# A change to a kernel

A Trainium2 kernel in Tile. Each change is traced through the code before it is run; then its result is given, and at the end why.

## The inputs

From the reference program:

~~~python
D_MODEL = 1024
BATCH = 1
SEQ = 512
DEPTH = 1
HEAD_DIM = 64
N_HEADS_FOX = 8
N_HEADS_DSA = 8
N_IDX_HEADS = 8
IDX_DIM = 64
TOPK_MAX = 256
Q_BLOCK = 128
N_BUCKETS = 32
MAX_DISTANCE = 128
D_FF = 2816
EPS = 1e-6
NEG_INF = -1e30
FOX_W = N_HEADS_FOX * HEAD_DIM
DSA_W = N_HEADS_DSA * HEAD_DIM
IDX_Q_W = N_IDX_HEADS * IDX_DIM
IN_SPLITS = (FOX_W, FOX_W, FOX_W, N_HEADS_FOX,
             DSA_W, HEAD_DIM, HEAD_DIM,
             IDX_Q_W, IDX_DIM, N_IDX_HEADS,
             D_MODEL, D_MODEL)
IN_WIDTH = 3 * FOX_W + N_HEADS_FOX + DSA_W + 2 * HEAD_DIM + IDX_Q_W + IDX_DIM + N_IDX_HEADS + 2 * D_MODEL
kernel_name = "hybrid_fox_dsa_macaron_gated"
_drawn_inputs = setup_inputs
def setup_inputs(seed: int = 0) -> dict:
    key = jax.random.key(seed)
    ks = jax.random.split(key, 24)
    f32 = jnp.float32
    def dense(k, fan_in, fan_out):
        return jax.random.normal(k, (fan_in, fan_out), f32) * fan_in ** -0.5
    def gain(k, n):
        return 1.0 + 0.02 * jax.random.normal(k, (n,), f32)
    return {
        "x": jax.random.normal(ks[0], (BATCH, SEQ, D_MODEL), f32),
        "ffn1_norm": gain(ks[1], D_MODEL),
        "ffn1_w_gate": dense(ks[2], D_MODEL, D_FF),
        "ffn1_w_up": dense(ks[3], D_MODEL, D_FF),
        "ffn1_w_down": dense(ks[4], D_FF, D_MODEL),
        "mix_norm": gain(ks[5], D_MODEL),
        "w_in": dense(ks[6], D_MODEL, IN_WIDTH),
        "b_forget": 1.0 + 0.1 * jax.random.normal(ks[7], (N_HEADS_FOX,), f32),
        "fox_q_norm": gain(ks[8], HEAD_DIM),
        "fox_k_norm": gain(ks[9], HEAD_DIM),
        "dsa_q_norm": gain(ks[10], HEAD_DIM),
        "dsa_k_norm": gain(ks[11], HEAD_DIM),
        "rel_bias": 0.5 * jax.random.normal(ks[12], (N_BUCKETS, N_HEADS_DSA), f32),
        "w_branch_a": dense(ks[13], FOX_W, D_MODEL),
        "w_branch_b": dense(ks[14], DSA_W, D_MODEL),
        "w_out": dense(ks[15], D_MODEL, D_MODEL),
        "ffn2_norm": gain(ks[16], D_MODEL),
        "ffn2_w_gate": dense(ks[17], D_MODEL, D_FF),
        "ffn2_w_up": dense(ks[18], D_MODEL, D_FF),
        "ffn2_w_down": dense(ks[19], D_FF, D_MODEL),
    }
def setup_inputs(seed=0):
    import zlib
    import numpy as np
    out = dict(_drawn_inputs(seed))
    spreads = {}
    factors = {'ffn1_norm': 4.753,
     'mix_norm': 4.041,
     'b_forget': 4.808,
     'fox_q_norm': 8.0,
     'fox_k_norm': 8.0,
     'dsa_q_norm': 8.0,
     'dsa_k_norm': 8.0,
     'ffn2_norm': 7.522,
     'rel_bias': 3.072}
    for name, (base, spread) in spreads.items():
        noise = np.random.default_rng([zlib.crc32(name.encode()), seed]).standard_normal(out[name].shape)
        drawn = base * np.exp(spread * noise) if base else spread * noise
        out[name] = __import__('jax').numpy.asarray(drawn.astype(out[name].dtype))
    for name, factor in factors.items():
        out[name] = (out[name] * factor).astype(out[name].dtype)
    return out
~~~

## The kernel

This version passes the check below. Parts that the changes do not touch are left out, as marked.

~~~python
from contextlib import ExitStack, nullcontext
from itertools import chain, cycle
import numpy as np
import concourse.bass as bass
import concourse.tile as tile
from concourse import mybir
from concourse.masks import make_identity
from concourse._compat import with_exitstack
F32 = mybir.dt.float32
F32R = mybir.dt.float32r
AF = mybir.ActivationFunctionType
OP = mybir.AluOpType
AX = mybir.AxisListType
PSUM = bass.MemoryType.PSUM
P = 128
T = 512
NT = T // P
D = 1024
KD = D // P
DFF = 2816
KF = DFF // P
FILL = (2.1, 2.3, 2.0, 2.0, 1.7, 1.7, 1.7, 1.7, 2.0, 2.0, 1.4, 1.5, 1.2, 1.2, 1.9, 2.3)
FILL_LAST = 0.8
FILL_IX = 0.5
TOPK_PRE, TOPK_BEAT = 1.3, 1
W_COLS, W_AT = 1088, 8
EARLY_GATES = 4
MM = 0.64
WARM = 9
H = 8
DH = 64
TOPK = 128
EPS = 1e-6
BIG = 1e30
S_W = 208
GA = ("g_ffn1", "g_mix", "g_ffn2")
GROUPS = ((0, 8), (8, 16), (16, 22))
PLAIN = {1: 6, 2: 0}
HT = T // 2
HK = KD // 2
@with_exitstack
def tile_hybrid_layer(ctx: ExitStack, tc: tile.TileContext, a: dict):
    nc = tc.nc
    V, S, G, PE = nc.vector, nc.scalar, nc.gpsimd, nc.tensor
    ctx.enter_context(tc.manual_schedule(engines={mybir.EngineType.PE}))
    const = ctx.enter_context(tc.tile_pool(name="const", bufs=1))
    xpool = ctx.enter_context(tc.tile_pool(name="xpool", bufs=1))
    wpool = ctx.enter_context(tc.tile_pool(name="wpool", bufs=3))
    tmp = ctx.enter_context(tc.tile_pool(name="tmp", bufs=6))
    small = ctx.enter_context(tc.tile_pool(name="small", bufs=4))
    psum = ctx.enter_context(tc.tile_pool(name="psum", bufs=1, space=PSUM))
    def acc_tile(name):
        return psum.tile([P, T], F32, tag="acc", bufs=3, name=name)
    def tmp_tile(name):
        return tmp.tile([P, T], F32, tag="t", name=name)
    ones = const.tile([P, P], F32, name="ones")
    G.memset(ones, 1.0)
    idle = psum.tile([P, T], F32, tag="pt", bufs=2, name="idle")
    for _ in range(WARM):
        PE.matmul(idle[:, 0:P], ones, ones, start=True, stop=True)
    ident = const.tile([P, P], F32, name="ident")
    make_identity(nc, ident)
    trin = const.tile([P, P], F32, name="trin")
# ... lines 64 to 66 left out
    cpos = const.tile([P, P], F32, name="cpos")
# ... lines 68 to 70 left out
    nhalf = const.tile([P, 8], F32, name="nhalf")
    G.memset(nhalf, -0.5)
    gains = const.tile([P, 3, KD], F32, name="gains")
    x = [const.tile([P, T], F32, name=f"x{d}") for d in range(KD)]
    hg = const.tile([P, 4], F32, name="hg")
    bf = const.tile([P, H], F32, name="bf")
    xh, xl = [None] * KD, [None] * KD
    def stream(i, dtype, name):
        return xpool.tile([P, 2 * T], dtype, tag=f"X{i}", name=name)
    ssq = [None]
    lo_eng, added = [V], []
    first = None
    raw_tags = cycle(("ra", "rb", "rc"))
    def raw_tile(tag):
        return wpool.tile([P, 1024], F32, tag=tag, bufs=1, name=tag)
    def split_w(raw, f=1024, at=0):
        wh, wl = (wpool.tile([P, W_COLS], F32R, tag=nm, name=nm)[:, at:at + 1024] for nm in ("wh", "wl"))
        S.copy(wh[:, :f], raw[:, :f])
        V.tensor_sub(wl[:, :f], raw[:, :f], wh[:, :f].bitcast(F32))
        return wh, wl
    def load_w(src, n, m, raw=None, at=0, by_dma=False):
        f = n * m
        if raw is None:
            raw = raw_tile(next(raw_tags))
        wh, wl = (wpool.tile([P, W_COLS], F32R, tag=nm, name=nm)[:, at:at + 1024] for nm in ("wh", "wl"))
        with tc.high_priority(offset=1 if first else 30):
            nc.sync.dma_start(raw[:, :f].rearrange("p (n m) -> p n m", n=n), src)
            S.copy(wh[:, :f], raw[:, :f])
            if by_dma:
                S.mul(wl[:, :f], wh[:, :f].bitcast(F32), -1.0)
                added.append(G.dma_start(wl[:, :f].rearrange("p (n m) -> p n m", n=n), src, accum_op=OP.add))
            else:
                lo_eng[0].tensor_sub(wl[:, :f], raw[:, :f], wh[:, :f].bitcast(F32))
        return (wh[:, :f].rearrange("p (n m) -> p n m", n=n),
                wl[:, :f].rearrange("p (n m) -> p n m", n=n))
    def mm3(out, lh, ll, rh, rl, start, stop, **more):
        PE.matmul(out, lh, rh, start=start, stop=False, **more)
        PE.matmul(out, lh, rl, start=False, stop=False, **more)
        PE.matmul(out, ll, rh, start=False, stop=stop, **more)
    def prep(d, gi):
        g = gains[:, gi, d:d + 1]
        if d % 2 == 0:
            for i, (part, nm) in enumerate(((xh, "xh"), (xl, "xl"))):
                t = stream(HK * i + d // 2, F32R, nm)
                part[d], part[d + 1] = t[:, :T], t[:, T:]
        S.mul(xh[d], x[d], g)
        V.scalar_tensor_tensor(xl[d], x[d], g, xh[d].bitcast(F32), op0=OP.mult, op1=OP.subtract)
    def square(d, pool=None):
        sq = (tmp.tile([P, T], F32, tag="ssq", bufs=1, name="ssq") if d == 0 else
              pool.tile([P, T], F32, name=f"sq{d}") if pool else tmp_tile("sq"))
        S.activation(sq, x[d], AF.Square)
        return sq
    def add_square(d, sq=None):
        sq = sq or square(d)
        if d == 0:
            ssq[0] = sq
        else:
            V.tensor_add(ssq[0], ssq[0], sq)
    def norm_stats():
        ps = psum.tile([P, T], F32, tag="pt", bufs=2, name="ps_ssq")
        for t in range(NT):
            PE.matmul(ps[:, t:t + 1], ssq[0][:, t * P:(t + 1) * P], ones[:, 0:1], start=True, stop=True)
        v = small.tile([P, NT], F32, tag="v", name="v")
        V.tensor_scalar(v, ps[:, 0:NT], 1.0 / D, EPS, op0=OP.mult, op1=OP.add)
        r = small.tile([P, NT], F32, tag="rstd", bufs=2, name="rstd")
        G.tensor_tensor(r, v, nhalf[:, 0:NT], op=OP.pow)
        yield r
        pb = psum.tile([P, T], F32, tag="pt", bufs=2, name="ps_rb")
        for t in range(NT):
            PE.transpose(pb[:, t * P:(t + 1) * P], r[:, t:t + 1].to_broadcast([P, P]), ident)
        rb = tmp.tile([P, T], F32, tag="rb", bufs=1, name="rb")
        V.tensor_copy(rb, pb)
        yield rb
    def split_to(parts, src, behind=None):
        h, l = parts
        S.copy(h, src)
        with tc.issue_after(behind.ins) if behind else nullcontext():
            V.tensor_sub(l, src, h.bitcast(F32))
    def fm_product(w, name, midway={}, ps=None):
        ps = acc_tile(name) if ps is None else ps
        for k in range(KD):
            mm3(ps, w[0][:, k], w[1][:, k], xh[k], xl[k], k == 0, k == KD - 1)
            if k in midway:
                midway[k]()
        return ps
    def merge_in(d, ps, neg, lows, parts):
        k, g = d % HK, gains[:, 2, d:d + 1]
        lo, hi = slice(0, HT), slice(HT, T)
        cast = done = None
        def behind(ins):
            return tc.issue_after(ins.ins) if ins else nullcontext()
        def scaled(h, l, cols):
            with behind(cast):
                S.mul(h, x[d][:, cols], g)
            with behind(done):
                V.scalar_tensor_tensor(l, x[d][:, cols], g, h.bitcast(F32), op0=OP.mult, op1=OP.subtract)
        if d < HK:
            V.tensor_add(x[d], ps, x[d])
            xn, ta = tmp_tile("xn"), tmp_tile("ta")
            S.mul(xn[:, hi], x[d][:, hi], g)
            scaled(*parts["b1"], lo)
            V.scalar_tensor_tensor(ta[:, lo], x[d][:, lo], g, xn[:, hi], op0=OP.mult, op1=OP.subtract)
            lows[k] = xn, ta
            add_square(d)
            return None
        (xn, ta), tb = lows[k], tmp_tile("tb")
        V.tensor_add(x[d][:, hi], ps[:, hi], x[d][:, hi])
        first = V.scalar_tensor_tensor(tb[:, lo], x[d][:, hi], neg, ta[:, lo], op0=OP.mult, op1=OP.subtract)
        with behind(first):
            V.tensor_add(x[d][:, lo], ps[:, lo], x[d][:, lo])
        h, l = parts["tb"]
        cast = S.copy(h[:, lo], tb[:, lo])
        V.scalar_tensor_tensor(ta[:, hi], x[d][:, hi], g, xn[:, hi], op0=OP.mult, op1=OP.subtract)
        done = V.tensor_sub(l[:, lo], tb[:, lo], h[:, lo].bitcast(F32))
        with behind(done):
            V.scalar_tensor_tensor(tb[:, hi], x[d][:, lo], neg, tb[:, lo], op0=OP.mult, op1=OP.subtract)
        split_to(parts["ta"], ta, done)
        split_to([z[:, hi] for z in parts["tb"]], tb[:, hi], done)
        scaled(*parts["b2"], slice(0, T))
        with behind(cast):
            sq = square(d)
        with behind(done):
            add_square(d, sq)
        return done
    def halves(pool):
        pool.tile([P, 8], F32, name="pad")
        return {nm: [pool.tile([P, HK * cols], F32R, name=nm + i).rearrange("p (k t) -> p k t", k=HK) for i in "hl"]
                for nm, cols in (("b1", HT), ("tb", T), ("ta", T), ("b2", T))}
    def ffn(n, nxt, parts=lambda d: [slice(0, T)], ops=None, behind=None):
        wg, wu, wp, wd = (a.get(f"w_{nm}{n}") for nm in ("gate", "up", "pair", "down"))
        merged = ops is not None
        plains = PLAIN[n]
        with ExitStack() as ffn_ctx:
            ap = ffn_ctx.enter_context(tc.tile_pool(name=f"ffn{n}", bufs=1))
            act = {}
            if merged:
                ap.tile([P, 56], F32, name="pad")
            else:
                ops = halves(ffn_ctx.enter_context(tc.tile_pool(name=f"halves{n}", bufs=1)))
            def part(nm, k):
                return [t[:, k] for t in ops[nm]]
            def act_tiles(f):
                q, lo = f // 2, next(lo for lo, hi in GROUPS if lo <= f < hi)
                j = q - lo // 2
                if q not in act:
                    act[q] = ([ap.tile([P, 2 * T], F32R, tag=f"a{j}{i}", name=f"a{i}") for i in "hl"]
                              if j < 3 else [stream(6 + i, F32R, "ax") for i in range(2)])
                return [t[:, f % 2 * T:f % 2 * T + T] for t in act[q]]
            def split_act(f, u, late):
                h, l = act_tiles(f)
                S.copy(h, u)
                if late:
                    S.mul(l, h.bitcast(F32), -1.0)
                    G.dma_start(l, u, accum_op=OP.add)
                else:
                    V.tensor_sub(l, u, h.bitcast(F32))
            def activate(f, pg, pu, rb):
                g = tmp_tile("g")
                V.tensor_mul(g, pg, rb)
                S.activation(g, g, AF.Silu)
                u = tmp_tile("u")
                V.tensor_mul(u, pu, rb)
                V.tensor_mul(u, u, g)
                split_act(f, u, 1 < f < plains)
            def combine(k):
                xn = ap.tile([P, 2 * T], F32, tag="rd", name="xn")
                lo, hi = xn[:, :T], xn[:, T:]
                for dst, d in ((lo, k), (hi, k + HK)):
                    V.scalar_tensor_tensor(dst, x[d], gains[:, 0, d:d + 1], rbs[0], op0=OP.mult, op1=OP.mult)
                split_to(part("b1", k), lo[:, :HT])
                yield
                ta, tb = tmp_tile("ta"), tmp_tile("tb")
                V.tensor_sub(ta[:, :HT], lo[:, :HT], lo[:, HT:])
                V.scalar_tensor_tensor(tb[:, :HT], ta[:, :HT], -1.0, hi[:, HT:], op0=OP.mult, op1=OP.subtract)
                V.tensor_sub(ta[:, HT:], hi[:, HT:], lo[:, HT:])
                V.scalar_tensor_tensor(tb[:, HT:], tb[:, :HT], -1.0, hi[:, :HT], op0=OP.mult, op1=OP.subtract)
                split_to(part("tb", k), tb)
# ... lines 248 to 250 left out
                yield
            def moving(nm, half):
                sl = slice(half * HT, half * HT + HT)
                return [t if nm == "b1" else t[:, :, sl] for t in ops[nm]]
# ... lines 255 to 260 left out
                def __init__(self, raw, loads, split, run, frees=""):
                    self.raw, self.loads, self.split, self.run, self.frees = raw, loads, split, run, frees
            free = {"ra", "rb", "rc", "re"} | ({"rd"} if merged else set())
            def plain(src, f, run):
                raw = {}
                def split():
                    return [t[:, :f * P].rearrange("p (n m) -> p n m", n=f) for t in split_w(raw["a"][0], f * P)]
                return Step(raw, [("a", f, src)], split, run, "a")
            pg = [None]
            def run_gate(f):
                def run(w):
                    spare = psum.tile([P, T], F32, tag="s", bufs=2, name="pg2") if (n, f) == (1, 2) else None
                    pg[0] = fm_product(w, "pg", ps=spare)
                return run
            def run_up(f):
                def run(w):
                    if f == 1:
                        pu = fm_product(w, "pu", mid, psum.tile([P, T], F32, tag="s", bufs=2, name="pu1"))
                        activate(0, *pair0, held[0])
                        rbs.append(held[0])
                    else:
                        pu = fm_product(w, "pu")
                    if f == 0:
                        pair0.extend((pg[0], pu))
                    else:
                        activate(f, pg[0], pu, rbs[0])
                return run
            def pair_steps(q, last):
                t, raw = {}, {}
                def view(ps):
                    return ps.rearrange("p (m t) -> p m t", m=2)
                def product(bank, w, b, start):
                    wh, wl = (z.rearrange("p (m k c) -> p m k c", m=2, k=HK) for z in w)
                    for m in range(2):
                        for k in range(HK):
                            mm3(bank[:, m * HT:(m + 1) * HT], wh[:, m, k], wl[:, m, k], b[0][:, k], b[1][:, k],
                                start and m == 0 and k == 0, m == 1 and k == HK - 1, skip_group_check=not start)
                def finish(f, gu):
                    if merged:
                        V.tensor_mul(gu[:, 0], gu[:, 0], held[0])
                    S.activation(gu[:, 0], gu[:, 0], AF.Silu)
                    V.tensor_mul(gu[:, 1], gu[:, 1], gu[:, 0])
                    split_act(f, gu[:, 1], not last)
                def gu_tile():
                    return stream(2 + next(gu_at), F32, "gu").rearrange("p (m t) -> p m t", m=2)
                def split_a():
                    t["s1"] = stream(0, F32, "s1")
                    V.tensor_add(t["s1"], raw["c"][0], raw["d"][0])
                    return split_w(raw["a"][0])
                def split_s2():
                    t["s2"] = stream(1, F32, "s2")
                    V.tensor_add(t["s2"], t["s1"], raw["a"][0])
                    w = split_w(t["s2"])
                    if merged:
                        G.dma_start(t["s2"], load["b"][2], accum_op=OP.add)
                    return w
                def split_s1():
                    with tc.issue_after(behind.ins) if merged and q == 0 else nullcontext():
                        return split_w(t["s1"])
                def split_s3():
                    V.tensor_add(raw["c"][0], raw["c"][0], raw["a"][0])
                    return split_w(raw["c"][0])
                def split_s4():
                    if merged:
                        return split_w(t["s2"])
                    V.tensor_add(t["s2"], t["s2"], raw["b"][0])
                    return split_w(t["s2"])
                def run_a(w):
                    t["A"] = acc_tile("pA")
                    product(t["A"], w, moving("b1", 0), True)
                    t["c1"] = tmp_tile("c1")
                    S.copy(t["c1"], t["A"])
                def run_s2(w):
                    t["B"] = acc_tile("pB")
                    product(t["B"], w, moving("tb", 0), True)
                    if merged and q == 0:
                        next(stats)
                    t["u2"] = tmp_tile("u2")
                    V.tensor_add(t["u2"], t["B"], t["c1"])
                def run_s1(w):
                    t["C"] = acc_tile("pC")
                    product(t["C"], w, moving("ta", 0), True)
                def run_s3(w):
                    product(t["B"], w, moving("ta", 1), False)
                    if merged and q == 0:
                        held.append(next(stats))
                        rbs.append(ap.tile([P, T], F32, name="rbh"))
                        S.mul(rbs[0], held[0], 0.5)
                    u3 = tmp_tile("u3")
                    V.tensor_add(u3, t["B"], t["c1"])
                    t["gu1"], t["gu2"] = gu_tile(), gu_tile()
                    V.scalar_tensor_tensor(t["gu2"][:, :, HT:], view(t["C"]), -1.0, view(u3), op0=OP.mult, op1=OP.subtract)
                def run_b(w):
                    product(t["A"], w, moving("b2", 0), False)
                    S.copy(t["gu1"][:, :, :HT], view(t["A"]))
                def run_d(w):
                    product(t["B"], w, moving("tb", 1), False)
                    V.scalar_tensor_tensor(t["gu2"][:, :, :HT], view(t["B"]), -1.0, view(t["c1"]), op0=OP.mult, op1=OP.subtract)
                    finish(2 * q + 1, t["gu2"])
                def run_s4(w):
                    product(t["C"], w, moving("b2", 1), False)
                    V.tensor_add(t["gu1"][:, :, HT:], view(t["C"]), view(t["u2"]))
                    finish(2 * q, t["gu1"])
                load = {z: (z, 0, wp[q - plains // 2, i]) for i, z in enumerate("abcd")}
                return [Step(raw, [load["c"], load["d"], load["a"]], split_a, run_a),
                        Step(raw, [], split_s2, run_s2),
                        Step(raw, [load["b"]], split_s1, run_s1),
                        Step(raw, [], split_s3, run_s3, "ac"),
                        Step(raw, [], lambda: split_w(raw["b"][0]), run_b, "b" if merged else ""),
                        Step(raw, [], lambda: split_w(raw["d"][0]), run_d, "d"),
                        Step(raw, [], split_s4, run_s4, "" if merged else "b")]
            def run_down(d, lo, hi, open_downs):
                order = [k for k in range(hi - lo - 2)] + [hi - lo - 1, hi - lo - 2]
                end = hi == KF
                def products(w, ps, ks, cols):
                    for k in ks:
                        h, l = act_tiles(lo + k)
                        mm3(ps, w[0][:, k], w[1][:, k], h[:, cols], l[:, cols], k == order[0], k == order[-1])
                def update(d, ps, cols):
                    if merged:
                        yd = tmp_tile("yd")[:, cols]
                        V.tensor_mul(yd, ps, rbs[0][:, cols])
                        V.tensor_add(x[d][:, cols], x[d][:, cols], yd)
                    else:
                        V.scalar_tensor_tensor(x[d][:, cols], ps, 0.5, x[d][:, cols], op0=OP.mult, op1=OP.add)
                    if end:
                        nxt(d, cols)
                def run(w):
                    if d < 2:
                        ps = acc_tile("pd")
                        products(w, ps, order[:-2], slice(0, T))
                        open_downs.append((d, w, ps))
                        if d == 1:
                            for e, w, ps in open_downs:
                                products(w, ps, order[-2:], slice(0, T))
                                update(e, ps, slice(0, T))
                        return
                    for cols in parts(d) if end else [slice(0, T)]:
                        ps = acc_tile("pd")[:, cols]
                        products(w, ps, order, cols)
                        update(d, ps, cols)
                return run
            steps = []
            gu_at = cycle(range(4))
            for lo, hi in GROUPS:
                for f in range(lo, min(hi, plains)):
                    if f or not first:
                        steps += [plain(wg[f], KD, run_gate(f)), plain(wu[f], KD, run_up(f))]
                for q in range(max(lo, plains) // 2, hi // 2):
                    steps += pair_steps(q, 2 * q + 2 == hi)
                open_downs = []
                steps += [plain(wd[d][:, lo:hi], hi - lo, run_down(d, lo, hi, open_downs)) for d in range(KD)]
                steps[1 - KD].ahead = 2
            if first:
                pg[0], pu = acc_tile("pg"), acc_tile("pu")
                for k in range(KD):
                    for ps, w in zip((pg[0], pu), first):
                        PE.matmul(ps, w[k][0], xh[k], start=k == 0, stop=False)
                        PE.matmul(ps, w[k][1], xh[k], start=False, stop=False)
                        PE.matmul(ps, w[k][0], xl[k], start=False, stop=k == KD - 1)
                first.clear()
                pair0.extend((pg[0], pu))
            queue = [(i, ld) for i, st in enumerate(steps) for ld in st.loads]
            ws, used = {}, [*(next(raw_tags) for _ in range(3)), "rd", "re"] if merged else []
            def load():
                i, (key, f, src) = queue.pop(0)
                tag = max(sorted(free), key=lambda z: used[::-1].index(z) if z in used else len(used))
                free.remove(tag)
                used.append(tag)
                t = ap.tile([P, 1024], F32, tag=tag, name=tag) if tag in ("rd", "re") else raw_tile(tag)
                steps[i].raw[key] = t, tag
                nc.sync.dma_start(t[:, :f * P].rearrange("p (n m) -> p n m", n=f) if f else t, src)
            def look_ahead(i):
                for j in range(i, min(i + steps[i].ahead, len(steps))):
                    if j not in ws:
                        while queue and queue[0][0] <= j:
                            load()
                        ws[j] = steps[j].split()
                        free.update(steps[j].raw[z][1] for z in steps[j].frees)
                while queue and queue[0][0] <= i + 6 and free:
                    load()
            for i, st in enumerate(steps):
                look_ahead(i)
                st.run(ws[i])
                if rbs and combos:
                    for _ in range(2):
                        if next(combos, "end") == "end":
                            combos = None
                            free.add("rd")
                            break
    first = [[], []]
    with tc.tile_pool(name="begin", bufs=1) as bp, tc.manual_schedule(
            engines={mybir.EngineType.SP, mybir.EngineType.Activation, mybir.EngineType.DVE}):
        squares = []
        S.dma_start(x[0], a["x"][:, 0, :])
        for d in range(KD):
            for dst, src, at in zip(first, ("w_gate1", "w_up1"), ({0: (0, 2), 2: (2, 8)}, {1: (0, 4), 4: (4, 8)})):
                if d in at:
                    lo, hi = at[d]
                    w = load_w(a[src][0][:, lo:hi], hi - lo, P, bp.tile([P, 1024], F32, name=f"raw{d}"))
                    dst += [(w[0][:, k], w[1][:, k]) for k in range(hi - lo)]
            if d:
                nc.sync.dma_start(x[d], a["x"][:, d, :])
            else:
                nc.sync.dma_start(gains, a["gains"])
            prep(d, 0)
            if d > 3:
                squares.append(square(d - 4, bp))
        squares += [square(d, bp) for d in range(4, KD)]
        for d in range(KD):
            add_square(d, squares[d])
    nc.sync.dma_start(hg, a["hgain"])
    nc.sync.dma_start(bf, a["bforget"])
    gq = const.tile([P, 2], F32, name="gq")
    V.tensor_scalar(gq, hg[:, 0:2], -0.125, None, op0=OP.mult)
    ffn(1, lambda d, cols: (prep(d, 1), add_square(d)))
    with ExitStack() as merge_ctx, ExitStack() as mix_ctx, ExitStack() as att_ctx:
        mp = mix_ctx.enter_context(tc.tile_pool(name="mix", bufs=1))
        at = att_ctx.enter_context(tc.tile_pool(name="att", bufs=1))
        lo_eng[0] = G
        norm = norm_stats()
        rt = rb = None
        tn, fv, iq, pA, ga, gb = {}, {}, [], [], [], []
        sg = at.tile([P, NT, S_W - 128], F32, name="sg")
        sd = [at.tile([P, NT, 2, DH], F32, tag="cb", bufs=2, name="sd") for _ in range(2)]
        dkh = at.tile([P, T], F32R, name="dkh")
        dkl = at.tile([P, T], F32R, name="dkl")
        dvv = at.tile([P, NT, P], F32R, name="dvv")
        cum = at.tile([P, NT, H], F32, name="cum")
        ncum = at.tile([P, NT, H], F32, name="ncum")
        dram = att_ctx.enter_context(tc.tile_pool(name="dram", bufs=1, space=bass.MemoryType.DRAM))
        cum_rows = dram.tile([H, T], F32, name="cum_rows")
        wi = at.tile([P, NT, H], F32, name="wi")
        sc = [None] + [at.tile([P, P * (i + 1)], F32, name=f"sc{i}") for i in range(1, NT)]
        marks = []
        def mark(ins, late):
            marks.append((prod.total + late, ins))
        def evac_split(ps, g, hi, lo):
            S.mul(hi, ps, g)
            mark(V.scalar_tensor_tensor(lo, ps, g, hi.bitcast(F32), op0=OP.mult, op1=OP.subtract), 1.0)
        def qk_scale(src, nh):
            sq = tmp_tile("sqh")
            S.activation(sq[:, :nh * DH], src, AF.Square)
            ss = small.tile([P, 8], F32, tag="ss", name="ss")
            V.tensor_reduce(ss[:, :nh], sq[:, :nh * DH].rearrange("p (h d) -> p h d", d=DH), axis=AX.X, op=OP.add)
            ins = V.tensor_scalar(ss[:, :nh], ss[:, :nh], 1.0 / DH, EPS, op0=OP.mult, op1=OP.add)
            mark(ins, 3.5)
            r = small.tile([P, 8], F32, tag="rh", name="rh")
            G.tensor_tensor(r[:, :nh], ss[:, :nh], nhalf[:, :nh], op=OP.pow)
            return r
        def transposed(cols, name):
            ps = psum.tile([P, T], F32, tag="pt", bufs=2, name=name)
            for t in range(NT):
                PE.transpose(ps[:, t * P:(t + 1) * P], cols(t), ident)
            return ps
        def stack_split(ps, nm):
            out = []
            for hf in range(2):
                own, oth = sides(hf)
                st = at.tile([P, T], F32R, tag=nm[hf], bufs=2, name="st")
                S.copy(st[own], ps[own])
                V.tensor_sub(st[oth], ps[own], st[own].bitcast(F32))
                out.append(st)
            return out
        def sides(hf):
            return slice(hf * DH, hf * DH + DH), slice(DH - hf * DH, P - hf * DH)
        def split_own(ps, g, own, hi, lo):
            S.mul(hi, ps[own], g[own])
            mark(V.scalar_tensor_tensor(lo, ps[own], g[own], hi.bitcast(F32), op0=OP.mult, op1=OP.subtract), 1.0)
        def stack_mm(out, st, k, i, n):
            b = slice(i * P, (i + 1) * P)
            PE.matmul(out[:, :n], st[:, b], k[0][:, :n], start=True, stop=False)
            PE.matmul(out[:, :n], st[:, b], k[1][:, :n], start=False, stop=True)
        def fm_proj(w, moving, kn, done):
            def run():
                ps = acc_tile("ps_f")
                wh, wl = w()
                for k in range(kn):
                    mm3(ps, wh[:, k], wl[:, k], moving[0][k], moving[1][k], k == 0, k == kn - 1)
                    if k < kn - 1:
                        yield MM
                done(ps)
                yield MM
            return run
        def tm_proj(ws, cols, done):
            def run():
                ps = [acc_tile("ps_t")[:, :2 * cols].rearrange("p (u c) -> p u c", u=2) for _ in range(2)]
                for c in range(2):
                    wh, wl = ws[c]()
                    for t in range(NT):
                        for kk in range(4):
                            k = 4 * c + kk
                            mm3(ps[t // 2][:, t % 2], xh[k][:, t * P:(t + 1) * P], xl[k][:, t * P:(t + 1) * P],
                                wh[:, kk], wl[:, kk], k == 0 and t % 2 == 0, k == KD - 1 and t % 2 == 1)
                            if (c, t, kk) != (1, 3, 3):
                                yield MM / 2
                done(ps)
                yield MM / 2
            return run
        chunks = []
        def weight(src, n, m, at=0, by_dma=False):
            me = len(chunks)
            chunks.append([(src, n, m, None, at, by_dma), None])
            def take():
                for c in chunks[me:me + 3]:
                    if c[1] is None:
                        c[1] = load_w(*c[0])
                return chunks[me][1]
            return take
        def small_done(ps):
            nonlocal rt
            rt = next(norm)
            for t in range(NT):
                p = ps[t // 2][:, t % 2]
                S.mul(sd[1][:, t], p[:, None, DH:2 * DH].to_broadcast([P, 2, DH]), rt[:, t:t + 1])
                S.mul(sg[:, t], p[:, 128:S_W], rt[:, t:t + 1])
                S.mul(sd[0][:, t], p[:, None, 0:DH].to_broadcast([P, 2, DH]), rt[:, t:t + 1])
                V.tensor_scalar(wi[:, t], sg[:, t, 72:80], rt[:, t:t + 1], DH ** -0.5 * H ** -0.5,
                                op0=OP.mult, op1=OP.mult)
        def iq_done(ps):
            iq.extend(stack_split(ps, ("qh", "ql") if len(iq) < 4 else ("ph", "pl")))
        def normed(key):
            def done(ps):
                out = []
                for b in range(2):
                    kn = mp.tile([P, T], F32, tag="tn", bufs=8, name="kn")
                    kv = kn.rearrange("p (u c) -> p u c", u=2)
                    for u in range(2):
                        S.mul(kv[:, u], ps[b][:, u], rt[:, 2 * b + u:2 * b + u + 1])
                    r = qk_scale(kn, H)
                    kh = kn.rearrange("p (h d) -> p h d", d=DH)
                    G.tensor_mul(kh, kh, r[:, :, None].to_broadcast([P, H, DH]))
                    out.append(kv)
                tn[key] = out
            return done
        def values(hf):
            def done(ps):
                for t in range(NT):
                    vt = mp.tile([P, 4, P], F32R, tag=f"r{2 * t + hf}", name="fv")
                    src = ps[t // 2][:, t % 2].rearrange("p (h d) -> p h d", d=DH)
                    S.mul(vt[:, :, 0:DH], src, rt[:, t:t + 1])
                    mark(V.scalar_tensor_tensor(vt[:, :, DH:P], src, rt[:, t:t + 1], vt[:, :, 0:DH].bitcast(F32),
                                                op0=OP.mult, op1=OP.subtract), 1.5)
                    fv[t, hf] = vt
            return done
        def keep_branch(ps):
            t = mp.tile([P, T], F32, tag=f"r{len(pA)}", name="pA")
            S.copy(t, ps)
            pA.append(t)
        def keep_gate(ps):
            g = mp.tile([P, T], F32, tag="tn", bufs=8, name="ga")
            V.tensor_mul(g, ps, rb)
            ga.append(g)
        def keep_gate_b(ps):
            g = mp.tile([P, T], F32, tag="kh" if len(gb) < 3 else "kl", bufs=3, name="gb")
            V.tensor_mul(g, ps, rb)
            gb.append(g)
        def tm256(name, n, done):
            return tm_proj([weight(a[name][n][:, 4 * c:4 * c + 4], 4, 256, W_AT, True) for c in range(2)], 256, done)
        oA = ([mp.tile([P, T], F32R, tag=f"oh{c}", name="oAh") for c in range(4)],
              [mp.tile([P, T], F32R, tag=f"ol{c}", name="oAl") for c in range(4)])
# ... lines 622 to 632 left out
            def __init__(self):
                self.at, self.gen, self.debt, self.total = 0, None, 0.0, 0.0
            def step(self):
                while self.at < len(units):
                    if self.gen is None:
                        self.gen = units[self.at]()
                    us = next(self.gen, None)
                    if us is not None:
                        self.total += us
                        return us
                    self.gen, self.at = None, self.at + 1
                return None
            def run(self, us, upto=None):
                self.debt += us
                while self.debt > 0 and self.at < (len(units) if upto is None else upto):
                    d = self.step()
                    if d is None:
                        break
                    self.debt -= d
                self.debt = min(self.debt, 0.0)
            def finish(self, upto):
                while self.at < upto:
                    self.step()
        prod = Products()
        prod.finish(2)
        rb = next(norm)
        ikh = mp.tile([P, T], F32R, tag="kh", bufs=3, name="ikh")
        ikl = mp.tile([P, T], F32R, tag="kl", bufs=3, name="ikl")
        prod.run(0.3 * MM)
        ps = transposed(lambda t: sd[1][:, t].rearrange("p a d -> p (a d)"), "ps_ik")
        S.copy(ikh, ps)
        V.tensor_sub(ikl, ps, ikh.bitcast(F32))
        def dsa_keys():
            for t in range(NT):
                r = qk_scale(sd[0][:, t, 0], 1)
                V.tensor_scalar(sd[0][:, t], sd[0][:, t], r[:, 0:1], None, op0=OP.mult)
                S.copy(dvv[:, t, 0:64], sg[:, t, 0:64])
                V.tensor_sub(dvv[:, t, 64:128], sg[:, t, 0:64], dvv[:, t, 0:64].bitcast(F32))
            yield
            evac_split(transposed(lambda t: sd[0][:, t].rearrange("p a d -> p (a d)"), "ps_dk"), hg[:, 3:4], dkh, dkl)
        def forget():
            z = small.tile([P, NT, H], F32, tag="z", bufs=1, name="z")
            V.tensor_add(z, sg[:, :, 64:72], bf[:, None, :].to_broadcast([P, NT, H]))
            na = small.tile([P, NT, H], F32, tag="na", bufs=1, name="na")
            V.scalar_tensor_tensor(na, z, -1.0, z, op0=OP.mult, op1=OP.min)
            e = small.tile([P, NT, H], F32, tag="e", bufs=1, name="e")
            S.activation(e, na, AF.Exp)
            u1 = small.tile([P, NT, H], F32, tag="u1", bufs=1, name="u1")
            V.tensor_scalar(u1, e, 1.0, None, op0=OP.add)
            ln = small.tile([P, NT, H], F32, tag="ln", bufs=1, name="ln")
            S.activation(ln, u1, AF.Ln)
            cr = small.tile([P, NT, H], F32, tag="cr", bufs=1, name="cr")
# ... lines 685 to 689 left out
            lf = small.tile([P, NT, H], F32, tag="lf", bufs=1, name="lf")
            V.scalar_tensor_tensor(lf, z, 0.0, ln, op0=OP.min, op1=OP.subtract)
            yield
            pc = psum.tile([P, T], F32, tag="s", bufs=2, name="pc")
# ... lines 694 to 699 left out
            ps = psum.tile([P, T], F32, tag="s", bufs=2, name="ps_ct")
# ... lines 701 to 705 left out
        def topk_steps():
            for r in range(TOPK // 8):
                for i in range(1, NT):
                    m8 = small.tile([P, 8], F32, tag="m8", bufs=6, name="m8")
                    V.max(m8, sc[i])
                    yield
                    V.match_replace(out=sc[i], in_to_replace=m8, in_values=sc[i], imm_value=-3e38)
                    yield
            for i in range(1, NT):
                V.tensor_scalar(sc[i], sc[i], -2e38, BIG, op0=OP.is_gt, op1=OP.mult)
                yield
# ... lines 717 to 719 left out
        def topk_run(n):
            nonlocal topk_debt
            topk_debt += n
            while marks and marks[0][0] <= prod.total:
                anchor[0] = marks.pop(0)[1]
            with tc.issue_after(anchor[0].ins) if anchor[0] else nullcontext():
                while topk_debt >= 1:
                    next(topk, 0)
                    topk_debt -= 1
        for h in range(H):
# ... lines 730 to 732 left out
            for i in range(1, NT):
                n = P * (i + 1)
                prod.run(FILL_IX)
                ps = psum.tile([P, T], F32, tag="s" if (h * 3 + i) % 2 else "pt", bufs=2, name="ps_ix")
# ... lines 737 to 748 left out
        def softmax_block(g, i, q, k, bias, pr, st):
            n = P * (i + 1)
            b = bias(i)
            ps = psum.tile([P, T], F32, tag="s", bufs=2, name="ps_qk")
            stack_mm(ps, q[g % 2], k[g % 2], i, n)
            p = at.tile([P, n], F32, tag=f"p{i}", bufs=2, name="p")
# ... lines 755 to 761 left out
        def flip(j, pr):
            pt = psum.tile([P, T], F32, tag="pt", bufs=2, name="pt")
            for i in range(j, NT):
                PE.transpose(pt[:, i * P:(i + 1) * P], pr[i][:, j * P:(j + 1) * P], ident)
            ph = at.tile([P, T], F32R, tag="ph", bufs=2, name="ph")
            pl = at.tile([P, T], F32R, tag="pl", bufs=2, name="pl")
            sl = slice(j * P, T)
            S.copy(ph[:, sl], pt[:, sl])
            V.tensor_sub(pl[:, sl], pt[:, sl], ph[:, sl].bitcast(F32))
            return ph, pl
        def weigh(po, j, vv, ph, pl):
            sl = slice(j * P, T)
            PE.matmul(po[:, sl], vv, ph[:, sl], start=(j == 0), stop=False)
            PE.matmul(po[:, sl], vv, pl[:, sl], start=False, stop=(j == NT - 1))
# ... lines 776 to 788 left out
        def columns(tiles, c, name):
            return transposed(lambda t: tiles[t // 2][:, t % 2, c * P:(c + 1) * P], name)
        def get_q(g):
            nm, c = ("fq", g // 2) if g < H else ("dq", g // 2 - 4)
            prod.finish({"fq0": 7, "fq1": 10, "dq0": 12, "dq1": 13}[f"{nm}{c // 2}"])
            gain = gq[:, 0:1] if g < H else gq[:, 1:2]
            ps = columns(tn[f"{nm}{c // 2}"], c % 2, "ps_q")
            out = [at.tile([P, T], F32R, tag=tag, bufs=2, name="st") for tag in ("qh", "ql")]
            for hf, st in enumerate(out):
                own, oth = sides(hf)
                split_own(ps, gain, own, st[own], st[oth])
            return out
        def get_k(g):
# ... lines 802 to 806 left out
            for hf in range(2):
                own, oth = sides(hf)
                k = [mp.tile([P, T], F32R, tag=tag, bufs=3, name=tag) for tag in ("kh", "kl")]
# ... lines 810 to 814 left out
        def get_bias(g):
            cb = at.tile([P, T], F32, tag="cb", bufs=2, name="cb")
            nc.sync.dma_start(cb, cum_rows[g:g + 1, :].to_broadcast([P, T]) if g < H else a["rel"][g - H])
            def bias(i):
                n = P * (i + 1)
                b = tmp_tile("b")
                if g < H:
                    with tc.issue_after(added[-2].ins) if g == 0 else nullcontext():
                        G.tensor_scalar(b[:, :n], cb[:, :n], 1.0, ncum[:, i, g:g + 1], op0=OP.mult, op1=OP.add)
                    G.affine_select(out=b[:, i * P:n], in_=b[:, i * P:n], compare_op=OP.is_ge, fill=BIG, base=0,
                                    pattern=[[-1, P]], channel_multiplier=1)
                else:
                    G.tensor_sub(b[:, :n], sc[i] if i else cpos, cb[:, T - n:T])
                return b[:, :n]
            return bias
        ahead = {}
# ... lines 831 to 846 left out
        def value_step(g, j):
            nonlocal flipped, po, oB
            new = (g, j, *flip(j, probs[g])) if g < 2 * H else None
            if flipped:
                fg, fj, ph, pl = flipped
                if fj == 0:
                    po = psum.tile([P, T], F32, tag="pv", name="po")
# ... lines 854 to 859 left out
                if fj == NT - 1:
                    if fg == H:
                        prod.finish(n_fox + EARLY_GATES + KD)
                        oB = ([mp.tile([P, T], F32R, tag=f"oh{c}", name="oBh") for c in range(4)],
                              [mp.tile([P, T], F32R, tag=f"ol{c}", name="oBl") for c in range(4)])
                    head_out(fg, po, oA if fg < H else oB)
            flipped = new
        def limit(g, s):
            return 13 if g < 6 else 13 + EARLY_GATES if 4 * g + s < 4 * 9 + 2 else len(units)
        for g in range(2 * H):
# ... lines 870 to 872 left out
            st = [small.tile([P, NT], F32, tag=nm, name=nm) for nm in ("mn", "rs")]
# ... lines 874 to 896 left out
        with tc.tile_pool(name="late", bufs=1, side="right") as lp:
            mh, ml = [], []
            for d in range(4, KD):
                ps = fm_product(load_w(a["w_gb"][d], KD, P), "ps_gb")
                g = (mp.tile([P, T], F32, tag="kl", bufs=3, name="gb") if d < 6 else
                     lp.tile([P, T], F32, name=f"gb{d}"))
                V.tensor_mul(g, ps, rb)
                gb.append(g)
            for d in range(KD):
                sa = lp.tile([P, T], F32, tag="sa", bufs=2, name="sa")
                S.activation(sa, ga[d], AF.Sigmoid)
                V.tensor_mul(pA[d], pA[d], sa)
            for d in range(KD):
# ... lines 910 to 917 left out
                mh.append(lp.tile([P, T], F32R, name=f"mh{d}"))
                ml.append(lp.tile([P, T], F32R, name=f"ml{d}"))
# ... lines 920 to 922 left out
            ops = halves(merge_ctx.enter_context(tc.tile_pool(name="halves2", bufs=1)))
            gneg = lp.tile([P, KD], F32, name="gneg")
# ... lines 925 to 932 left out
            lp.tile([P, 24], F32, name="pad")
        ffn(2, lambda d, cols: nc.sync.dma_start(a["y"][:, d, cols], x[d][:, cols]),
            lambda d: [slice(0, T)] if d < KD - 1 else [slice(0, T // 2), slice(T // 2, T)], ops, last)
def _fm(w):
    k, n = w.shape
    return w.reshape(k // P, P, n // P, P).transpose(2, 1, 0, 3)
def _tm(w):
    k, n = w.shape
    return w.reshape(k // P, P, n).transpose(1, 0, 2)
def _tm256(w):
    k, n = w.shape
    return w.reshape(k // P, P, n // 256, 256).transpose(2, 1, 0, 3)
def _bucket(rel):
    rel = np.asarray(rel)
    me = 16
    relf = np.maximum(rel, 1).astype(np.float32)
    large = me + (np.log(relf / np.float32(me)) / np.float32(np.log(8.0)) * np.float32(16)).astype(np.int32)
    return np.where(rel < me, rel, np.minimum(large, 31))
# ... lines 951 to 980 left out
def kernel(**inputs):
# ... lines 982 to 987 left out
    for name, arr in lay.items():
        arrays[f"in_{name}_dram"] = arr
        aps[name] = nc.dram_tensor(f"in_{name}_dram", arr.shape, mybir.dt.from_np(arr.dtype), kind="ExternalInput").ap()
    aps["y"] = nc.dram_tensor("out_0_dram", (P, KD, T), F32, kind="ExternalOutput").ap()
# ... lines 992 to 997 left out
~~~

## The check

Each version is built for the chip and then run in the instruction-level simulator with its race detector on. The run must end, and the outputs must be finite and agree with the reference within bounds. A version can fail by a data race, a semaphore race, a deadlock, NaN or inf, wrong values, a read of memory that it has not written, or a refusal by the build. The simulator fills memory that was never written with NaN and refuses most reads of bytes that still belong to an earlier tile. Tile gives a tile its slot at its first write; tiles of one tag take their slots in the order in which the code first writes them, while other ready work may be reordered; a deadlock over slots is found when the kernel is built. The race detector takes semaphore waits and drains, with what follows from them, as order. Queue order serves between TensorE's matmuls and transposes, except in the row-tile case below; on another engine it does not order a compute instruction's write after an earlier compute instruction's read, whatever the distance. It also counts as data races, when nothing orders them, two engines on one PSUM bank and 32-partition quadrant, reads included; two matmuls from different row tiles of one tiling mode into one bank and quadrant; and two Pool instructions in which different Q7 cores both read or both write the same 16 partitions, the cores being counted from each operand's start partition. A wait on an engine's compute instruction covers its earlier compute instructions. Most reads of SBUF or PSUM bytes last written under another tensor's name are refused, padding included.

## Change 1, to the kernel above

~~~diff
--- before.py
+++ after.py
@@ -26,7 +26,7 @@
 W_COLS, W_AT = 1088, 8
 EARLY_GATES = 4
 MM = 0.64
-WARM = 9
+WARM = 7
 H = 8
 DH = 64
 TOPK = 128
@@ -113,11 +113,14 @@
             for i, (part, nm) in enumerate(((xh, "xh"), (xl, "xl"))):
                 t = stream(HK * i + d // 2, F32R, nm)
                 part[d], part[d + 1] = t[:, :T], t[:, T:]
-        S.mul(xh[d], x[d], g)
+        if first and d == 0:
+            V.tensor_scalar(xh[d], x[d], g, None, op0=OP.mult)
+        else:
+            S.mul(xh[d], x[d], g)
+        yield
         V.scalar_tensor_tensor(xl[d], x[d], g, xh[d].bitcast(F32), op0=OP.mult, op1=OP.subtract)
-    def square(d, pool=None):
-        sq = (tmp.tile([P, T], F32, tag="ssq", bufs=1, name="ssq") if d == 0 else
-              pool.tile([P, T], F32, name=f"sq{d}") if pool else tmp_tile("sq"))
+    def square(d):
+        sq = tmp.tile([P, T], F32, tag="ssq", bufs=1, name="ssq") if d == 0 else tmp_tile("sq")
         S.activation(sq, x[d], AF.Square)
         return sq
     def add_square(d, sq=None):
@@ -413,12 +416,15 @@
                 steps[1 - KD].ahead = 2
             if first:
                 pg[0], pu = acc_tile("pg"), acc_tile("pu")
-                for k in range(KD):
-                    for ps, w in zip((pg[0], pu), first):
-                        PE.matmul(ps, w[k][0], xh[k], start=k == 0, stop=False)
-                        PE.matmul(ps, w[k][1], xh[k], start=False, stop=False)
-                        PE.matmul(ps, w[k][0], xl[k], start=False, stop=k == KD - 1)
-                first.clear()
+                for ks in ((0, 1), (2, 3), (4, 5), (6, 7)):
+                    for k in ks:
+                        for ps, w in zip((pg[0], pu), first):
+                            PE.matmul(ps, w[k][0], xh[k], start=k == 0, stop=False)
+                        for ps, w in zip((pg[0], pu), first):
+                            PE.matmul(ps, w[k][1], xh[k], start=False, stop=False)
+                    for k in ks:
+                        for ps, w in zip((pg[0], pu), first):
+                            PE.matmul(ps, w[k][0], xl[k], start=False, stop=k == KD - 1)
                 pair0.extend((pg[0], pu))
             queue = [(i, ld) for i, st in enumerate(steps) for ld in st.loads]
             ws, used = {}, [*(next(raw_tags) for _ in range(3)), "rd", "re"] if merged else []
@@ -430,15 +436,23 @@
                 t = ap.tile([P, 1024], F32, tag=tag, name=tag) if tag in ("rd", "re") else raw_tile(tag)
                 steps[i].raw[key] = t, tag
                 nc.sync.dma_start(t[:, :f * P].rearrange("p (n m) -> p n m", n=f) if f else t, src)
-            def look_ahead(i):
-                for j in range(i, min(i + steps[i].ahead, len(steps))):
+            def look_ahead(i, ahead=None):
+                for j in range(i, min(i + (ahead or steps[i].ahead), len(steps))):
                     if j not in ws:
                         while queue and queue[0][0] <= j:
                             load()
                         ws[j] = steps[j].split()
                         free.update(steps[j].raw[z][1] for z in steps[j].frees)
-                while queue and queue[0][0] <= i + 6 and free:
+                while not ahead and queue and queue[0][0] <= i + 6 and free:
                     load()
+            if first:
+                first.clear()
+                with tc.manual_schedule(engines={mybir.EngineType.SP, mybir.EngineType.Activation,
+                                                 mybir.EngineType.DVE}):
+                    add_square(0)
+                    look_ahead(0, 2)
+                    for d in range(1, KD):
+                        add_square(d)
             for i, st in enumerate(steps):
                 look_ahead(i)
                 st.run(ws[i])
@@ -451,29 +465,54 @@
     first = [[], []]
     with tc.tile_pool(name="begin", bufs=1) as bp, tc.manual_schedule(
             engines={mybir.EngineType.SP, mybir.EngineType.Activation, mybir.EngineType.DVE}):
-        squares = []
-        S.dma_start(x[0], a["x"][:, 0, :])
-        for d in range(KD):
-            for dst, src, at in zip(first, ("w_gate1", "w_up1"), ({0: (0, 2), 2: (2, 8)}, {1: (0, 4), 4: (4, 8)})):
-                if d in at:
-                    lo, hi = at[d]
-                    w = load_w(a[src][0][:, lo:hi], hi - lo, P, bp.tile([P, 1024], F32, name=f"raw{d}"))
-                    dst += [(w[0][:, k], w[1][:, k]) for k in range(hi - lo)]
-            if d:
-                nc.sync.dma_start(x[d], a["x"][:, d, :])
-            else:
-                nc.sync.dma_start(gains, a["gains"])
-            prep(d, 0)
-            if d > 3:
-                squares.append(square(d - 4, bp))
-        squares += [square(d, bp) for d in range(4, KD)]
-        for d in range(KD):
-            add_square(d, squares[d])
+        raws = {}
+        def fetch(src, lo, hi, eng=nc.sync):
+            raws[src, lo] = raw = bp.tile([P, 1024], F32, name=f"{src}{lo}")[:, :(hi - lo) * P]
+            eng.dma_start(raw.rearrange("p (n m) -> p n m", m=P), a[src][0][:, lo:hi])
+        def fetch_x(d, eng=nc.sync):
+            eng.dma_start(x[d], a["x"][:, d, :])
+        def split_both(lo):
+            for src in ("w_gate1", "w_up1"):
+                parts = [wpool.tile([P, W_COLS], F32R, tag=nm, name=nm)[:, :raws[src, lo].shape[1]] for nm in ("wh", "wl")]
+                S.copy(parts[0], raws[src, lo])
+                raws[src, lo] = raws[src, lo], parts
+            yield
+            for dst, src in zip(first, ("w_gate1", "w_up1")):
+                raw, (wh, wl) = raws[src, lo]
+                V.tensor_sub(wl, raw, wh.bitcast(F32))
+                dst += [(wh[:, at:at + P], wl[:, at:at + P]) for at in range(0, wh.shape[1], P)]
+            yield
+        fetch_x(0, S)
+        fetch("w_gate1", 0, 2)
+        fetch("w_up1", 0, 2, S)
+        nc.sync.dma_start(gains, a["gains"])
+        fetch_x(1)
+        for src in ("w_gate1", "w_up1"):
+            fetch(src, 2, 4)
+        for d in (2, 3):
+            fetch_x(d)
+        for src in ("w_gate1", "w_up1"):
+            fetch(src, 4, 8)
+        for d in range(4, KD):
+            fetch_x(d)
+        both, prepped = {lo: split_both(lo) for lo in (0, 2, 4)}, [prep(d, 0) for d in range(KD)]
+        next(both[0])
+        next(prepped[0])
+        next(both[0])
+        next(prepped[1])
+        for d in (0, 1):
+            next(prepped[d], 0)
+        for lo, ds in ((2, (2, 3)), (4, (4, 5, 6, 7))):
+            for _ in range(2):
+                next(both[lo])
+            for d in ds:
+                for _ in range(2):
+                    next(prepped[d], 0)
     nc.sync.dma_start(hg, a["hgain"])
     nc.sync.dma_start(bf, a["bforget"])
     gq = const.tile([P, 2], F32, name="gq")
     V.tensor_scalar(gq, hg[:, 0:2], -0.125, None, op0=OP.mult)
-    ffn(1, lambda d, cols: (prep(d, 1), add_square(d)))
+    ffn(1, lambda d, cols: (list(prep(d, 1)), add_square(d)))
     with ExitStack() as merge_ctx, ExitStack() as mix_ctx, ExitStack() as att_ctx:
         mp = mix_ctx.enter_context(tc.tile_pool(name="mix", bufs=1))
         at = att_ctx.enter_context(tc.tile_pool(name="att", bufs=1))
~~~

### Trace

1. Hunks in order.
   - `WARM` 9→7: matmuls into `idle` (tag `pt`).
   - `prep` becomes a generator with one yield; for `first and d == 0`, `xh[0]` is written by VectorE. `square` loses `pool`, so its tiles for d > 0 come from `tmp` (tag `t`, 6 slots).
   - The f=0 matmuls are regrouped by `ks`; `first.clear()` moves.
   - `look_ahead` takes `ahead`; a new manual block does `add_square(0)`, `look_ahead(0, 2)`, then squares 1 to 7.
   - The begin block has six raw tiles in `bp`, loads on two queues, and splits by `split_both` into tags `wh`/`wl` (3 slots each).
   - The `nxt` of ffn 1 calls `list(prep(d, 1))`.

2. `WARM`. The `idle` columns 0:P are written and never read in the printed lines. Each matmul has start and stop set, so two fewer change no value. Closed.

3. Are all `prep` generators driven to the end? In begin, `next(prepped[0])` makes the X0 and X4 tiles and writes `xh[0]`; `next(prepped[1])` uses `part[1]`, already set by d=0, and writes `xh[1]`. Then `next(prepped[d], 0)` for 0 and 1 writes `xl` and returns the default. For d=2..7, two `next` calls each write `xh`, then `xl`. The d=2 call creates X1 and X5 before d=3 runs; d=6 creates X3 and X7 before d=7. At the end of ffn 1, `list(prep(d, 1))` exhausts the generator before `add_square(d)`. No printed caller leaves a bare `prep(d, ...)`, and `merge_in` calls `square(d)` without a pool. Every `xh`/`xl` column block is written.

4. Is `V.tensor_scalar(xh[d], x[d], g, None, op0=OP.mult)` legal and exact enough? The operand `g` is `gains[:, gi, d:d + 1]`, a [P, 1] fp32 scalar, a form the Trainium skill's VectorE page allows. The output is an F32R tile in SBUF, as `xl` already is from VectorE. `xl[0]` subtracts the actual stored bits of `xh[0]`, so the pair still sums to x·g whatever rounding happened. When gi=1, `first` is `[]`, so ScalarE does it. Values hold.

5. Do the weight lists index correctly? `first` is `[[], []]`, truthy although both members are empty. `split_both(0)` appends two pairs to each list, widths 2·128=256; lo=2 appends two more; lo=4 has shape[1]=512 and appends four. Lists reach 8 entries in k order. The raw tile has 1024 columns, but the slice `[:, :(hi - lo) * P]` is what is loaded, copied and subtracted, so unwritten columns are not read. `raws[src, lo]` is replaced by a tuple only after the `parts` width and the copy used it. Both `next(both[lo])` calls land on existing yields. Names such as `w_gate10`, `w_up14` are distinct. `bp` holds 6·4 KiB = 24 KiB; before it held 4·4 + 7·2 = 30 KiB (sq1..sq7, with sq0 in `tmp`), so space shrinks.

6. Can six `wh` tiles in three slots deadlock? First writes are g0, u0, g2, u2, g4, u4, then steps 0 and 1. Call the slots 0, 1, 2.
   - g0→0, u0→1, g2→2 are free at once. u2→0 needs g0 released: the gate matmuls of k=0,1, the last being `w[k][0]` by `xl[k]`, plus the VectorE subtraction.
   - Those need `wl` of g0/u0, `xh[0..1]` and `xl[0..1]`. ScalarE's order is copy g0, copy u0, `xh[1]`, copy g2, copy u2; VectorE's is `xh[0]`, subs g0 and u0, `xl[0]`, `xl[1]`, subs g2, u2. All prerequisites precede the waiting copy.
   - g4→1 needs u0 released, from the same matmul group. u4→2 needs g2 released: group (2, 3) with `xh`/`xl` 2 and 3. These come before `next(both[4])` in the loop, on both engines.
   - `wl` has the same sequence at the subtractions, with the same releases.
   No wait points to a later item of its own queue.

7. Does the regrouped PE order agree with those releases? PE is manual, so its order is the code's. Groups (0,1), (2,3), (4,5), (6,7) each finish their `xl` products before the next group starts, so u2's wait on group (0,1) does not sit behind a matmul that reads u2. Group (4,5) first reads g4 and u4, whose slots were released by groups (0,1) and (2,3). Had all `xl` products been left to the end, u2 would have been stuck; they are not.

8. Are the accumulation flags right? `start=k == 0` holds only for the first `wh` matmul into each of `pg[0]` and `pu`, separate bank-sized `acc` tiles. Every later one adds. `stop=k == KD - 1` comes on the k=7 `xl` matmul, last for each tile: the final pair loop is k=6 gate, k=6 up, k=7 gate, k=7 up. There are 3·8 products per bank, each once. By the skill's PSUM page the start clears only its own bank. Closed.

9. Trace `look_ahead(0, 2)`. `ahead` is 2, so j=0,1. At j=0 the queue head is step 0; free is {ra, rb, rc, re} and all keys are equal, so `max` gives `ra`. After the split, `ra` is freed; at j=1 `ra` has index 0 while the others have 1, so `rb` is taken. Both are `wpool` tiles, so the loads do not touch `bp`'s former space. `while not ahead` skips further loads. In the main loop `look_ahead(0)` finds 0 and 1 in `ws`, so no split is repeated.

10. Can this second manual block cycle? Step 0's `wh` takes slot 0 after u2 (group 2,3); step 1's takes slot 1 after g4, needing groups (4,5) and (6,7), hence `xh`/`xl` up to 7, all earlier on ScalarE and VectorE. Squares follow: sq1..sq6 take six `t` slots and sq7 needs sq1 released by `tensor_add` of d=1. ScalarE order puts sq7 last; VectorE's add 1 waits only for sq0 and sq1, and comes after the step 1 subtraction. That subtraction awaits PE groups that need none of the squares. Closed.

11. Is `ssq[0]` complete when the norm reads it? `mid` and the start of `stats` are in left-out lines (255 to 260 region); `norm_stats` is a generator, so its body starts at its first `next`. The up product of f=1 takes `mid`, and it runs in the step loop, after all eight `add_square` calls are traced. `first.clear()` now follows both `if first` users, and the step list was built while `first` was truthy, so f=0 is still skipped once.

12. Weighing. No operand, index, flag or slot chain fails. The riskiest new access is the `wh` copy of u4 and step 1, reusing a slot whose readers are PE matmuls; the group loop with `xl` products inside each `ks` closes it. What remains open is how a second manual block behaves with the unordered loads of `hg` and `bf` between, which show no cycle in the printed lines. The forecast is a pass.

Verdict before the run: it passes the check (chance of passing: 83 in 100).

### Result

The version passed the check.

## Why change 1 passed

A near version deadlocked:

~~~text
DeadlockException: Deadlock detected!
Tile raw0_119 (needed by I-120, InstDMACopy from kernel.py::471) is waiting for a slot of tag 'raw0' (without tag= or offset=, a tile's tag is its name) of pool 'begin' (bufs=1); all of that tag's slots are held by raw0_117.
Tile raw2_125 (needed by I-126, InstDMACopy from kernel.py::471) is waiting for a slot of tag 'raw2' (without tag= or offset=, a tile's tag is its name) of pool 'begin' (bufs=1); all of that tag's slots are held by raw2_123.
[cut]
~~~

From that version to this one:

~~~diff
--- before.py
+++ after.py
@@ -468,5 +468,5 @@
         raws = {}
         def fetch(src, lo, hi, eng=nc.sync):
-            raws[src, lo] = raw = bp.tile([P, 1024], F32, name=f"raw{lo}")[:, :(hi - lo) * P]
+            raws[src, lo] = raw = bp.tile([P, 1024], F32, name=f"{src}{lo}")[:, :(hi - lo) * P]
             eng.dma_start(raw.rearrange("p (n m) -> p n m", m=P), a[src][0][:, lo:hi])
         def fetch_x(d, eng=nc.sync):
~~~

The riskiest place is the start of the ScalarE queue. `fetch("w_up1", 0, 2, S)` issues a load there ahead of `S.copy(parts[0], raws[src, lo])` for the gate weights, and the begin block schedules Activation manually, so its queue follows the code. What keeps this safe is `name=f"{src}{lo}"`: the tag is the tile's name, so `w_gate10` and `w_up10` each own the single slot of their tag in `bp` (`bufs=1`), and the load waits for no release.

The near version used `name=f"raw{lo}"`. Gate and up then shared `raw0`, and the message says `raw0_119`, needed by the DMA I-120, waits for the slot held by `raw0_117`. By code order these are the up and gate tiles. The gate tile is released only after its copy on ScalarE and its `V.tensor_sub(wl, raw, wh.bitcast(F32))`. The copy stands behind the waiting load on ScalarE's queue, which closes the cycle.

The `raw2` wait is likely a consequence: that load is on `nc.sync`, but the readers that would free its slot stand behind the blocked ScalarE load. A `raw2` clash alone is not run. The rule about tags comes from the message and the code. The build found the deadlock, so nothing reached a chip.

The trace in hindsight. Step 5 decided it: it states that names such as `w_gate10`, `w_up14` are distinct, and its 24 KiB against 30 KiB recounts correctly. It did not say why distinct names matter: under a shared tag the `w_up1` load on ScalarE would wait for a copy queued behind it.

Step 6's "ScalarE's order is copy g0, copy u0" is incomplete: `fetch_x(0, S)` and the `w_up1` load come first on that queue. Its `wh`/`wl` slot chain still holds.

Step 11 rested partly on left-out lines for `mid` and `stats`. The pass settles, for the simulator, step 12's doubt about the second manual block.

To carry over. When a change moves loads onto a manually ordered compute queue, check that each loaded tile's tag has a free slot without a release that stands later on that same queue; without `tag=` or `offset=`, the tile's name is the tag, so two loaded tiles given one name in one pool share its slots.
